# A change to a kernel

A Trainium2 kernel in Tile. Each change is traced through the code before it is run; then its result is given, and at the end why.

## The inputs

From the reference program:

~~~python
D_MODEL = 2048
BATCH = 1
SEQ = 256
DEPTH = 2
GRID_W = 64
CTX_LEN = 256
HD = 64
H_A = 8
D_A = H_A * HD
H_B = 12
HKV_B = 4
D_B = H_B * HD
KV_B = HKV_B * HD
H_C = 6
NOPE_C = 128
ROPE_DIM = 64
QK_C = NOPE_C + ROPE_DIM
V_C = 128
D_C = H_C * V_C
Q_LORA = 768
KV_LORA = 512
D_MIX = D_A + D_B + D_C
N_IN = 3 * D_A + D_B + 2 * KV_B + Q_LORA + KV_LORA + ROPE_DIM + D_MIX
NA_ROWS = 8
NA_COLS = 16
SW_WINDOW = 128
SW_BLOCK = 128
Q_BLOCK = 128
ROPE_BASE = 10000.0
ADA_SCALE = 0.5
EPS = 1e-6
NEG_INF = -1e30
DEPTH_2 = 1
MEM_LEN = 256
SG_CHUNK = 128
SG_GROUPS = 8
SG_WIDTH = D_MODEL // 2
SG_GROUP_DIM = SG_WIDTH // SG_GROUPS
GLA_HEADS = 4
GLA_DK = D_MODEL // 2
GLA_DV = D_MODEL
GLA_HEAD_K = GLA_DK // GLA_HEADS
GLA_HEAD_V = GLA_DV // GLA_HEADS
GLA_GATE_RANK = 16
GLA_TAU = 16.0
GLA_CHUNK = 64
GLA_LOG_DECAY_MIN = -1.0
XA_HEADS = 4
XA_HEAD_DIM = 128
XA_WIDTH = XA_HEADS * XA_HEAD_DIM
D_FF = 5632
CONV_WIDTH = 3
_drawn_inputs = setup_inputs
def setup_inputs(seed=0):
    out = dict(first_inputs(seed))
    for name, value in second_inputs(seed + 1).items():
        if name != "x":
            out[name + "_2"] = value
    return out
def setup_inputs(seed=0):
    import zlib
    import numpy as np
    out = dict(_drawn_inputs(seed))
    spreads = {}
    factors = {'norm_w': 8.0,
     'b_ada': 8.0,
     'qn_a': 8.0,
     'kn_a': 8.0,
     'rpb_a': 8.0,
     'qn_b': 8.0,
     'kn_b': 8.0,
     'sink_b': 8.0,
     'qa_norm': 8.0,
     'kva_norm': 8.0,
     'w_qb': 2.855,
     'qn_c': 8.0,
     'kn_c': 8.0,
     'sg_ln_b_2': 64.0,
     'ffn_conv_b_2': 31.608,
     'pre_norm_mix_2': 7.51,
     'sg_ln_g_2': 8.0,
     'sg_b_2': 8.0,
     'gla_w_gate2_2': 8.0,
     'gla_b_gate_2': 24.45,
     'gla_norm_g_2': 8.0,
     'post_norm_mix_2': 8.0,
     'pre_norm_xa_2': 8.0,
     'mem_norm_g_2': 8.0,
     'post_norm_xa_2': 8.0,
     'pre_norm_ffn_2': 8.0,
     'post_norm_ffn_2': 8.0}
    for name, (base, spread) in spreads.items():
        noise = np.random.default_rng([zlib.crc32(name.encode()), seed]).standard_normal(out[name].shape)
        drawn = base * np.exp(spread * noise) if base else spread * noise
        out[name] = __import__('jax').numpy.asarray(drawn.astype(out[name].dtype))
    for name, factor in factors.items():
        out[name] = (out[name] * factor).astype(out[name].dtype)
    return out
~~~

## The kernel

This version passes the check below. Parts that the changes do not touch are left out, as marked.

~~~python
import math
from contextlib import ExitStack
import numpy as np
import concourse.bass as bass
import concourse.tile as tile
from concourse import mybir
from concourse._compat import with_exitstack
from concourse.masks import make_identity
F32 = mybir.dt.float32
F32R = mybir.dt.float32r
AF = mybir.ActivationFunctionType
# ... lines 12 to 18 stand in the diff
EPS = 1e-6
NEG = -1e30
N_IN = 6208
# ... lines 22 to 26 left out
for _l in range(2):
# ... lines 28 to 30 left out
    _vt(f"gate{_l}", 16)
# ... lines 32 to 53 left out
def constants():
# ... lines 55 to 60 left out
    st = np.clip(qc - 8, 0, 48)
    put("amask", np.where((kc[None] >= st[:, None]) & (kc[None] < st[:, None] + 16), 0.0, NEG))
# ... lines 63 to 72 left out
    same = p[:, None] // 64 == p[None] // 64
# ... lines 74 to 77 left out
_N512 = lambda n, first=0: [[(first + 512 * j, 512)] for j in range(n)]
CHUNKS = {
# ... lines 80 to 96 left out
def packed(name, w):
    rows, chunks = CHUNKS[name]
    out = []
    for ch in chunks:
        x = np.concatenate([w[:, c:c + n] for c, n in ch], axis=1)
        out.append(x.reshape(rows // 256, 2, 128, -1).transpose(0, 2, 1, 3).ravel())
    return np.concatenate(out)
def packed_ada(w):
    x = w[0].reshape(16, 128, 3, D)
    out = [x[:, :, :2, 128 * k0:128 * (k0 + n)].ravel() for k0, n in PARTS]
    for l, a, b in ((0, 2, 3), (1, 0, 2), (1, 2, 3)):
        out.append(w[l][:, a * D:b * D].reshape(4, 512, -1, 128).transpose(0, 2, 3, 1).ravel())
    return np.concatenate(out)
class Weights:
    def __init__(self, ap, name):
        self.ap, self.at, o = ap, {}, 0
        rows, chunks = CHUNKS[name]
        for ch in chunks:
            self.at[tuple(ch)] = o
            o += rows * sum(n for _, n in ch)
    def block(self, k0, pieces):
        n = sum(m for _, m in pieces)
        return n, bass.AP(tensor=self.ap.tensor, offset=self.ap.offset + self.at[tuple(pieces)] + k0 * 128 * n,
                          ap=[[2 * n, 128], [n, 2], [1, n]])
class Act:
    def __init__(self, T, n, make):
        self.T, self.n, self.make, self.per, self.units = T, n, make, 512 // T, []
        self.limit, self.ahead = -(-n // self.per), 1
    def need(self, u):
        while len(self.units) < min(u + 1, self.limit):
            self.units.append(self.make(len(self.units)))
    def part(self, kt, which):
        u = kt // self.per
        self.need(u + self.ahead)
        o = kt % self.per * self.T
        return self.units[u][which][:, o:o + self.T]
    def tok(self, kt, col):
        return tuple(self.part(kt, w)[:, col * 128:col * 128 + 128] for w in (0, 1))
class Pair:
    def __init__(self, a, b):
# ... lines 137 to 154 stand in the diff
        self.sm = ctx.enter_context(tc.tile_pool(name="small", bufs=8))
        self.ps = ctx.enter_context(tc.tile_pool(name="psum", bufs=1, space=bass.MemoryType.PSUM))
# ... lines 157 to 175 left out
    def name(self, n):
        self.nu += 1
        return f"{n}_{self.nu}"
# ... lines 179 to 182 left out
    def B(self, name, tag=None, bufs=2, cols=512, dt=F32):
        return self.bp.tile([128, cols], dt, name=self.name(name), tag=tag or name, bufs=bufs)
    def psum(self, tag, name="p"):
        return self.ps.tile([128, 512], F32, name=self.name(f"{name}{tag}"), tag=tag,
                            bufs={"d": 4, "s": 2, "t": 1, "o": 1}[tag])
    def small(self, n=16):
        return self.sm.tile([128, 16], F32, name=self.name("sm"), tag="s", bufs=40)[:, :n]
# ... lines 190 to 226 stand in the diff
    def rstd(self, ss, n, count):
        nc = self.nc
# ... lines 229 to 232 left out
    def copy(self, out, in_, scale=None):
        nc = self.nc
        self.alt = (self.alt + 1) % 6
        if self.alt:
            if scale is None:
                nc.scalar.activation(out, in_, AF.Copy)
            elif isinstance(scale, float):
# ... lines 240 to 249 left out
    def halves(self, src, new=None):
        hi, lo = (new or self.U)("hi", dt=F32R), (new or self.U)("lo", dt=F32R)
# ... lines 252 to 256 left out
    def weights(self, w, k0, pieces):
        nc = self.nc
        raw = self.str.tile([128, 2, 512], F32, name=self.name("raw"), tag="raw", bufs=3)
# ... lines 260 to 262 left out
        for j in range(2):
            hi = self.str.tile([128, 512], F32R, name=self.name("hi"), tag="hi", bufs=4)
            lo = self.str.tile([128, 512], F32R, name=self.name("lo"), tag="lo", bufs=4)
            self.split(hi[:, :n], lo[:, :n], raw[:, j, :n])
            out.append((hi, lo))
        return out
    def dense(self, act, kts, w, pieces, cols, evac, what="d", skip={}):
# ... lines 270 to 272 left out
        for i in range(0, len(kts), 2):
            ks = kts[i:i + 2]
            wt = self.weights(w, ks[0], pieces)
            for (hi, lo), kt in zip(wt, ks):
                first, last = kt == kts[0], kt == kts[-1]
                for t in cols:
                    xh, xl = act.tok(kt, t)
                    a = slice(skip.get(t, 0), n)
# ... lines 281 to 287 stand in the diff
        nc = self.nc
        T, per, nk = act.T, act.per, act.n
        nt = sum(p[1] for p in pieces) // 128
        banks = [self.psum("d", what) for _ in range(-(-nt // per))]
        for k0 in range(0, nk, 2):
            for j, (hi, lo) in enumerate(self.weights(w, k0, pieces)):
                kt = k0 + j
                xh, xl = act.part(kt, 0), act.part(kt, 1)
                for c in range(nt):
                    s = slice(c * 128, c * 128 + 128)
                    p = banks[c // per][:, c % per * T:c % per * T + T]
                    nc.tensor.matmul(p, lhsT=hi[:, s], rhs=xh, start=kt == 0 and c % per == 0, stop=False,
# ... lines 300 to 306 stand in the diff
        ss, out = self.small(len(tiles)), self.small(1)
        for i, t in enumerate(tiles):
# ... lines 309 to 314 left out
    def unit(self, T, ks, src, gain=None, rb=None, shift=None, new=None):
        nc = self.nc
        n = len(ks) * T
        pt = self.psum("s", "tr")
        for j, kt in enumerate(ks):
            for t in range(T // 128):
                o = j * T + t * 128
                nc.tensor.transpose(pt[:, o:o + 128], src(kt, t), self.ident)
        if gain is None:
            return self.halves(pt[:, :n], new)
        h = self.temp("h")
        for j, kt in enumerate(ks):
            for s in range(T // 256):
                a = slice(j * T + s * 256, j * T + s * 256 + 256)
# ... lines 329 to 335 left out
        return self.halves(h[:, :n], new)
# ... lines 337 to 345 left out
    def normT(self, X, gain, shift=None, ss=None, now=False):
        T = 128 * len(X)
        per = 512 // T
        rb = []
        def row():
            r = [self.rstd(ss[t] if ss else self.sumsq(X[t]), 1, D) for t in range(len(X))]
            rb.append(self.rows(r, self.temp("rb", tag="rb", bufs=2)))
        def make(u):
            if not rb:
                row()
            return self.unit(T, [u * per + i for i in range(per)],
                             lambda kt, t: X[t][kt // 4][:, kt % 4 * 128:kt % 4 * 128 + 128], gain, rb[0], shift)
        if now:
            row()
        return Act(T, NKT, make)
    def scores(self, qk, nk, mask=None, sink=None):
# ... lines 362 to 374 left out
        P = self.temp("P", tag="P", bufs=3)
# ... lines 376 to 389 left out
    def PT(self, nk):
        return [self.temp("PT", tag="PT", bufs=5) for _ in range(nk // 256)]
# ... lines 392 to 401 left out
class Block1(K):
    def silu_c(self):
        nc = self.nc
        self.cv = self.B("cv", bufs=1, cols=32).rearrange("p (s k) -> p s k", s=2)
# ... lines 406 to 413 left out
    def ada_tile(self, l):
        if l not in self.adaT:
            self.adaT[l] = self.B(f"adaT{l}", bufs=1, cols=96).rearrange("p (b s k) -> p b s k", b=3, s=2)
# ... lines 417 to 425 left out
    def ada_pe(self, k0, n, cst, done):
# ... lines 427 to 429 left out
        st = {}
        def step(kt):
            if kt == 0:
                st[0] = self.psum("o", "ada")
            acc = st[0]
# ... lines 435 to 439 left out
            else:
                raws = [self.temp("raw", tag="PT", bufs=5) for _ in range(2)]
# ... lines 442 to 447 left out
        def end():
            sb = self.temp("ada")
            nc.scalar.activation(sb[:, :W], st[0][:, :W], AF.Copy)
# ... lines 451 to 461 left out
    def ada_steps(self, l, b0, nb, streams):
        nc = self.nc
        w, ns, n = self.a["w_ada"], len(streams), 16 * nb
        st = {}
# ... lines 466 to 483 left out
        def end():
# ... lines 485 to 493 left out
    def gate(self, l, s, n):
        nc = self.nc
        t = self.adaT[l]
        pt = self.psum("t", "gate")
        for j in range(4):
            nc.tensor.matmul(pt[:, 128 * j:128 * j + 128],
                             lhsT=t[:, 2, s, 4 * n + j:4 * n + j + 1].to_broadcast([128, 128]),
                             rhs=self.ident, start=True, stop=True, skip_group_check=True)
        g = self.N("G")
        self.copy(g, pt)
        return g
    def rope_tables(self, l):
        nc = self.nc
        self.rt = {}
        vb = self.a["vb64"]
# ... lines 509 to 554 left out
        return self.B(name, tag="N", bufs=8)
    def stacked(self, src, cols, scales, outs, pars, low=None, back=False):
# ... lines 557 to 567 left out
        half = lambda x: slice(64 * x, 64 * x + 64)
# ... lines 569 to 587 left out
        nc.scalar.activation(hi, x, AF.Identity, scale=sc)
        nc.vector.scalar_tensor_tensor(lo, x, sc, hi.bitcast(F32), op0=OP.mult, op1=OP.subtract)
# ... lines 590 to 607 left out
    def layer(self, l, h, hl, hcols, qcols, x_get, x_put):
# ... lines 609 to 612 left out
        T = 128 * len(qcols)
# ... lines 614 to 622 left out
            def f(t, ps, o=0):
                x = N[key, t] = self.N(key)
                self.copy(x[:, o:o + ps.shape[-1]], ps)
# ... lines 626 to 629 left out
        def vb_part(t, ps):
            if ("vb", t // 2) not in V:
                V["vb", t // 2] = self.U("vb")
            self.copy(V["vb", t // 2][:, t % 2 * 256:t % 2 * 256 + 256], ps)
        def cq_part(o):
            def f(t, ps):
                x = self.B("cqx", bufs=4, cols=256) if o == 0 else self.N("cq")
                self.copy(x[:, :ps.shape[-1]], ps)
                N.setdefault(("cq", t), []).append(x[:, :ps.shape[-1]])
            return f
        def ckv_part(o):
            def f(t, ps):
                n = min(512 - o, ps.shape[-1])
                if ("ckv", t) not in N:
                    N["ckv", t] = [self.N("ckv")]
                self.copy(N["ckv", t][0][:, o:o + n], ps[:, :n])
                if n < ps.shape[-1]:
                    N["kpe", t] = self.B("kpe", bufs=4, cols=64)
                    self.copy(N["kpe", t], ps[:, n:])
            return f
        def multi(*fs):
            def f(t, ps):
                o = 0
                for n, g in fs:
                    g(t, ps[:, o:o + n])
                    o += n
# ... lines 656 to 665 left out
        def q_stack(g, key, m, i, cols, scales):
            def go():
                for hd in (2 * m, 2 * m + 1):
                    if T == 512 or hd % 2 == 0:
                        u = self.U("q", dt=F32R)
                    Q[g, hd] = u[:, 512 - T:] if hd % 2 else u[:, :T]
# ... lines 672 to 681 left out
        def norm_b(key, t, nq, nk):
            x = N[key, t]
            xv = normed(x, nq + nk)
            if t < 2:
                o = N[key, t] = self.N("ro")
                ov = o.rearrange("p (n d) -> p n d", n=8)
                if nq:
                    self.rope(ov[:, :nq], xv[:, :nq], "qb", t)
                if nk:
                    self.rope(ov[:, nq:nq + nk], xv[:, nq:], "kb", t)
        gq, gk = self.gains[l, "qb"], self.v(f"kn_b{l}")
        q_sc, k_sc = ([0.125, gq] if both else [0.125]), [None, gk]
        def stages(fs):
            for f in fs:
                self.push(f)
        def attend(job, makes, ms):
            for i, m in enumerate(ms):
                if i + 1 < len(ms):
                    stages(makes[i + 1])
                queue(job, [m])
        lora, kpr, kss = {}, {}, {}
        def lora_norm(seg, cols, gname):
            src = {}
            n = sum(x.shape[-1] for x in N[seg, cols[0]])
            def norm(t):
                xs = N.pop((seg, t))
# ... lines 708 to 717 left out
        def proc_kpe():
            def go(t):
                x = N.pop(("kpe", t))
                kss[t] = self.B("kss", bufs=4, cols=1)
                nc.scalar.activation(self.temp("sq")[:, :64], x, AF.Square, accum_out=kss[t])
                kpr[t] = self.B("kpr", bufs=4, cols=64)
# ... lines 724 to 730 left out
        def job_ab(g, m, s):
            k0, nk, kts = keys(s)
            PTs, P, Hs = {}, {}, {}
            def load(hd, q):
                H = Hs[hd, q] = self.B("H", bufs=4, cols=256)
                Hv = H.rearrange("p (a b) -> p a b", a=4)
                rp = a["rp"]
                for r in range(2):
                    base = ((l * 8 + hd) * 15 + 7 - (2 * q + r)) * 128
                    nc.sync.dma_start(Hv[64 * r:64 * r + 64], bass.AP(tensor=rp.tensor, offset=rp.offset + base,
                                                                      ap=[[1, 64], [128, 4], [1, 64]]))
                nc.gpsimd.tensor_tensor(Hv, Hv, self.c("amask")[:, None, :].to_broadcast([128, 4, 64]), op=OP.add)
            def first(hd, q):
                t = 2 * s + q
                kw = {}
                if (hd, q) in Hs:
                    kw["mask"] = (0, Hs[hd, q])
                if g == "b":
                    kw["sink"] = (self.sink[:, hd:hd + 1], self.nsink[:, hd:hd + 1])
                    if s == 0:
                        kw["mask"] = (128, self.c("bm0")) if t == 0 else (0, self.c("bm1"))
                kv = hd // 3 if g == "b" else hd
                r = slice(kv % 2 * 64, kv % 2 * 64 + 64)
                x, ks = Q[g, hd][:, t * 128:t * 128 + 128], slice(k0, k0 + nk)
                P[hd, q] = self.scores([(x, KK[g, kv][:, ks]), (x[r], KL[g, kv // 2][r, ks])], nk, **kw)
            def second(hd, q):
                if q == 0:
                    PTs[hd] = self.PT(nk)
                self.turn(P.pop((hd, q)), nk, PTs[hd], q)
            def val(hd, kt):
                if g == "a":
                    return V["va", kt][:, hd * 64:hd * 64 + 64]
                o = kt % 2 * 256 + hd // 3 * 64
                return V["vb", kt // 2][:, o:o + 64]
            def end():
# ... lines 766 to 770 left out
                else:
                    self.copy(y, po)
# ... lines 773 to 781 stand in the diff
            st, P = {}, {}
            def first(q):
                tt = slice((2 * s + q) * 128, (2 * s + q) * 128 + 128)
                ks = slice(k0, k0 + nk)
                r = slice(po, po + 64)
                x, y, z = ([p[:, tt] for p in Q["c", hd]], [p[:, ks] for p in KK["c", hd]], Q["cr", hd][:, tt])
                P[q] = self.scores([(x[0], y[0]), *([(x[0], y[1]), (x[1], y[0])] if len(x) == 2 else []),
                                    (z, KK["cr", hd][:, ks]), (z[r], KL["cr", j][r, ks])], nk)
            def second(q):
                if q == 0:
                    st[0] = self.PT(nk)
                self.turn(P.pop(q), nk, st[0], q)
            def end():
                vs = [V[kt // 2, j][:, kt % 2 * 256 + hd % 2 * 128:kt % 2 * 256 + hd % 2 * 128 + 128] for kt in kts]
                p = self.values([(0, st[0], vs)], nk)
                ct = 10 + hd
# ... lines 798 to 805 stand in the diff
                    u = ct0 // per + i
                    if u * per >= 10:
                        Zu[u] = self.U("Z")
                        nc.scalar.activation(Zu[u], p, AF.Silu)
                        continue
# ... lines 811 to 814 left out
            self.side_rate = self.rates["z"]
            self.denseT(hl, w_in, [(4160 + 128 * ct0, 512)], evac, what=f"L{l}z")
        def dn(pieces, cols, evac, what, skip={}):
            self.side_rate = self.rates[what]
            self.dense(h if cols == hcols else hl, KTS, w_in, pieces, cols, evac, what=f"L{l}{what}", skip=skip)
        def queue(job, ms):
            for m in ms:
                for s in streams:
                    job(m, s)
# ... lines 824 to 826 left out
        def group_a():
            makes = []
            for m in range(4):
                q = q_stack("a", f"a{m // 2}", m, m % 2 * 2, qcols, a_sc[0])
                makes.append([q, k_stack("a", f"a{m // 2}", m, 4 + m % 2 * 2, a_sc[1])])
# ... lines 832 to 837 left out
        if both:
            self.first_products(h, w_in, [([(1024, 512)], to_va, lambda t: V["va", t]),
# ... lines 840 to 843 left out
            dn([(2560, 512)], hcols, multi((256, vb_part), (256, cq_part(0))), "vb")
# ... lines 845 to 852 left out
            dn([(3072, 512)], hcols, cq_part(256), "cq")
            lora_norm("cq", qcols, "qa_norm")
            dn([(3584, 288)], hcols, ckv_part(0), "ckv")
            dn([(3872, 288)], hcols, ckv_part(288), "ckv")
            lora_norm("ckv", hcols, "kva_norm")
# ... lines 858 to 861 left out
        else:
            dn([(2816, 256)], qcols, cq_part(0), "cq")
            dn([(1024, 512)], hcols, to_va, "va")
# ... lines 865 to 867 left out
            dn([(2304, 512)], hcols, multi((256, to_nat("kb")), (256, vb_part)), "kb")
            self.urge([lambda t=t: norm_b("kb", t, 0, 4) for t in hcols])
            dn([(3584, 288)], hcols, ckv_part(0), "ckv")
            dn([(3872, 288)], hcols, ckv_part(288), "ckv")
            lora_norm("ckv", hcols, "kva_norm")
            proc_kpe()
            self.urge([k_stack("b", "kb", i, 2 * i, k_sc) for i in range(2)])
            for i in range(2):
                dn([(1536 + 384 * i, 384)], qcols, to_nat(f"qb{i}"), "qb")
                makes = [[q_stack("b", f"qb{i}", 3 * i + k, 2 * k, qcols, q_sc)] for k in range(3)]
                self.urge([lambda t=t, i=i: norm_b(f"qb{i}", t, 6, 0) for t in qcols], makes[0])
                attend(jb, makes, range(3 * i, 3 * i + 3))
            dn([(3072, 512)], qcols, cq_part(256), "cq")
            lora_norm("cq", qcols, "qa_norm")
# ... lines 882 to 889 left out
        def r_stack(kind, j, src, cols, scales):
            def go():
                if kind == "q":
                    u = [self.U("q", dt=F32R) for _ in range(T // 256)]
                    outs, low = [u[0][:, :T], u[-1][:, 512 - T:]], None
                    Q["cr", 2 * j], Q["cr", 2 * j + 1] = outs
                else:
                    outs, low = [self.U("k", dt=F32R) for _ in range(2)], self.U("kl", dt=F32R)
# ... lines 898 to 903 left out
        def c_q(j):
            self.dense(lora["cq"], list(range(6)), wq, [(384 * j, 384)], qcols, to_nat("qc"), what=f"L{l}qc")
            src = {}
            xs = {t: N.pop(("qc", t)) for t in qcols}
# ... lines 908 to 921 left out
        def c_k(j):
# ... lines 923 to 930 left out
            self.dense(lora["ckv"], list(range(4)), wk, [(512 * j, 512)], hcols, evac, what=f"L{l}kc")
            src = {}
            xs = {t: N.pop(("kc", t)) for t in hcols}
# ... lines 934 to 938 left out
                for i in range(2):
                    nc.vector.tensor_scalar(x[:, 256 + 64 * i:320 + 64 * i], kpr[t], r[:, i:i + 1], None, op0=OP.mult)
# ... lines 941 to 947 stand in the diff
            c_k(j)
# ... lines 949 to 955 stand in the diff
            return self.halves(Yu[u])
        act = Act(T, NKT, gated)
        act.ahead = 0
        w_out = self.w(f"w_out{l}")
        xo, G_, ss = {}, {}, {}
        self.side_rate = self.rates["out"]
# ... lines 962 to 967 stand in the diff
                xo[t, j] = x_put(t, j)
                (nc.vector if j == 3 else nc.gpsimd).tensor_tensor(xo[t, j], src, tmp, op=OP.add)
                if j == 0:
                    ss[t] = self.small(4)
                nc.scalar.activation(self.temp("sq"), xo[t, j], AF.Square, accum_out=ss[t][:, j:j + 1])
                if both and s == 0:
# ... lines 974 to 980 stand in the diff
        for t in qcols:
            tot[t] = self.small(1)
            nc.vector.tensor_reduce(tot[t], ss[t], op=OP.add, axis=AX.X)
        return [[xo[t, j] for j in range(4)] for t in qcols], [tot[t] for t in qcols]
    def first_products(self, h, w, chunks):
        h.limit = 0
        def steps(i):
            k0, n = PARTS[i]
            def done():
                h.limit = k0 + n
                h.need(k0 + 1)
            return self.ada_pe(k0, n, self.cst, done)
        for f in steps(0):
            f()
        self.side_rate = self.rates["first"]
        for i, (k0, n) in enumerate(PARTS):
# ... lines 997 to 1008 stand in the diff
            self.bp = es.enter_context(tc.tile_pool(name="blk1", bufs=1))
            self.dram = es.enter_context(tc.tile_pool(name="dram", bufs=1, space=bass.MemoryType.DRAM))
            X = []
            for nm in ("x", "ctx"):
                for t in range(2):
                    X.append([self.U("x0") for _ in range(4)])
# ... lines 1015 to 1017 left out
            gt = self.B("gt", bufs=1, cols=8)
            for l in range(2):
                for i, (n, k, sc) in enumerate((("qn_a", "qa", 0.125), ("qn_b", "qb", 0.125),
# ... lines 1021 to 1026 left out
            self.cst = self.B("cstat", tag="cb").rearrange("p (k m) -> p k m", m=32)
# ... lines 1028 to 1032 left out
            h = self.normT(X, *mod(0, 0), now=True)
            self.spill = self.dram.tile([256, D], F32, name="x1d")
            def xget(l):
                def f(t, j):
                    u = self.B("xo", tag="raw2", bufs=3)
                    src = (a["x" if t < 2 else "ctx"][0], self.spill)[l]
                    nc.gpsimd.dma_start(u, src[t % 2 * 128:t % 2 * 128 + 128, j * 512:j * 512 + 512])
                    return u
# ... lines 1041 to 1047 stand in the diff
            hl.need(0)
            hc = self.normT(X[2:], *mod(1, 1), ss=ss[2:])
# ... lines 1050 to 1057 stand in the diff
class Block2(Block1):
    def bcast(self, off, n, new):
        vb = self.a["vb"]
        out = []
        for j in range(0, n, 512):
            t = new("row")
            self.nc.gpsimd.dma_start(t, bass.AP(tensor=vb.tensor, offset=vb.offset + off + j, ap=[[0, 128], [1, 512]]))
            out.append(t)
# ... lines 1066 to 1068 left out
    def post(self, X, off, out=None):
# ... lines 1070 to 1072 left out
        ss = [self.small(4) for _ in range(2)]
        def evac(j):
            def f(t, ps):
                nc.scalar.activation(self.temp("sq"), ps, AF.Square, accum_out=ss[t][:, j:j + 1])
                y[t, j] = self.U("y")
                nc.vector.tensor_mul(y[t, j], ps, g[j])
            return f
        def close():
            s2 = [self.small(4) for _ in range(2)]
            tot = []
            rs = []
            for t in range(2):
                s1 = self.small(1)
                nc.vector.tensor_reduce(s1, ss[t], op=OP.add, axis=AX.X)
                rs.append(self.rstd(s1, 1, D))
            for j in range(4):
                for t in range(2):
                    nc.vector.scalar_tensor_tensor(X[t][j], y[t, j], rs[t], X[t][j], op0=OP.mult, op1=OP.add)
                    if out is None:
                        nc.scalar.activation(self.temp("sq"), X[t][j], AF.Square, accum_out=s2[t][:, j:j + 1])
                    else:
                        nc.sync.dma_start(out[0, t * 128:t * 128 + 128, j * 512:j * 512 + 512], X[t][j])
            if out is None:
                for t in range(2):
                    tot.append(self.small(1))
# ... lines 1098 to 1100 left out
    def mixer(self, X, ss):
# ... lines 1102 to 1108 left out
        self.bp = es.enter_context(self.tc.tile_pool(name="mixa", bufs=1))
        glr, la, vs = {}, {}, {}
        gT = self.B("gT", bufs=1, cols=256)
        nc.vector.memset(gT[:32], 1.0)
        g2 = self.B("g2", bufs=1, cols=1024)
        nc.gpsimd.dma_start(g2[0:16, :], a["gla_w_gate2_2"])
        nc.gpsimd.dma_start(g2[16:17, :], a["gb"])
        sgw = self.B("sgw", bufs=1, cols=1024).rearrange("p (g t) -> p g t", g=8)
# ... lines 1117 to 1119 left out
        sgb = self.B("sgb", bufs=1, cols=1024)
        nc.gpsimd.dma_start(sgb[0:1, :], a["sgb"])
        def vs_part(j, o):
            def f(t, ps):
                if (t, j) not in vs:
                    vs[t, j] = self.U("vs")
                nc.scalar.activation(vs[t, j][:, o:o + ps.shape[-1]], ps, AF.Gelu)
            return f
        def e_first(t, ps):
            glr[t] = self.B(f"glr{t}", bufs=1, cols=16)
# ... lines 1130 to 1136 left out
        def decay(t, j):
# ... lines 1138 to 1140 left out
            l, e = self.B("la", tag="m", bufs=4), self.U("e")
# ... lines 1142 to 1152 left out
        self.push(rank)
        for f in (decay, decay2):
            for t in T2:
                for j in range(2):
                    self.push(lambda f=f, t=t, j=j: f(t, j))
        self.dense(h, KTS, w, [(1784, 264)], T2, vs_part(1, 248), what="vs")
        ec, en, eb = {}, {}, {}
        dec = self.B("dec", bufs=1, cols=32).rearrange("p (d c) -> p d c", d=8)
        def exps(ch):
            u, o = ch // 2, ch % 2 * 256
            if o == 0:
                ec[u], en[u], eb[u] = self.U("ec"), self.U("en"), self.U("eb")
            pt = self.psum("s", "ex")
            for t in T2:
                nc.tensor.matmul(pt[:, t * 256:t * 256 + 256], lhsT=la[t, ch // 4][:, ch % 4 * 128:ch % 4 * 128 + 128],
                                 rhs=self.cs[:, CS["tri"][0]:CS["tri"][0] + 256], start=True, stop=True,
                                 skip_group_check=True)
            pv = pt.rearrange("p (t k q) -> p k t q", t=2, k=2)
# ... lines 1171 to 1180 stand in the diff
        def sg_norm(t):
            sm = self.small(4)
# ... lines 1183 to 1193 left out
        def sg_mix(u):
# ... lines 1195 to 1203 left out
            sT[u] = self.B("sT", tag="m", bufs=4)
            self.copy(sT[u], pt)
        for t in T2:
            self.push(lambda t=t: sg_norm(t))
        for u in range(4):
            self.push(lambda u=u: sg_mix(u))
        V = {}
        def e_v(j):
            def f(t, ps):
                V[t, j] = self.U("v")
                self.copy(V[t, j], ps)
# ... lines 1215 to 1217 left out
        self.flush()
# ... lines 1219 to 1231 left out
        def gla(hd):
            qa, ka, kb = ec[hd], en[hd], eb[hd]
            at = self.B("gat")
            st = {}
            def inner():
                p = st[0] = self.psum("s", "gla")
# ... lines 1238 to 1242 left out
                for t in T2:
                    for d in range(2):
                        o = d * 256 + t * 128
                        nc.tensor.matmul(p[0:64, 256 + t * 64:320 + t * 64], lhsT=kb[:, o:o + 64],
# ... lines 1247 to 1251 left out
                for d in range(2):
                    o = d * 256
                    nc.scalar.activation(kb[:, o:o + 64], kb[:, o:o + 64], AF.Identity, scale=dec[:, 2 * hd + d, 1:2])
                    nc.scalar.activation(qa[:, o + 192:o + 256], qa[:, o + 192:o + 256], AF.Identity,
                                         scale=dec[:, 2 * hd + d, 2:3])
            def cross():
                p = self.psum("s", "glx")
                for d in range(2):
                    o = d * 256
                    nc.tensor.matmul(p[:, 0:128], lhsT=kb[:, o:o + 128], rhs=qa[:, o + 128:o + 256], start=d == 0,
                                     stop=d == 1)
                self.copy(at[:, 128:256], p[:, 0:128])
            def values(half):
                po = self.psum("o", "glv")
                for i in range(2):
                    c = slice((2 * half + i) * 128, (2 * half + i) * 128 + 128)
                    nc.tensor.matmul(po[:, i * 256:i * 256 + 256], lhsT=V[0, hd][:, c], rhs=at[:, 0:256], start=True,
                                     stop=False, skip_group_check=True)
                    nc.tensor.matmul(po[:, i * 256 + 128:i * 256 + 256], lhsT=V[1, hd][:, c], rhs=at[:, 256:384],
                                     start=False, stop=True, skip_group_check=True)
                O[hd, half] = self.U("o")
                nc.vector.tensor_copy(O[hd, half], po)
                st["sq", half] = self.B("osq")
                nc.scalar.activation(st["sq", half], O[hd, half], AF.Square)
            def norm():
                pn = self.psum("t", "gln")
                for t in T2:
                    for i in range(4):
                        o = i % 2 * 256 + t * 128
                        nc.tensor.matmul(pn[:, t:t + 1], lhsT=st["sq", i // 2][:, o:o + 128], rhs=self.ones[:, 0:1],
                                         start=i == 0, stop=i == 3, skip_group_check=True)
                r = self.rstd(pn[:, 0:2], 2, 512)
                st["r"] = r
            def scale():
                r = self.rows([st["r"][:, t:t + 1] for t in T2], self.B("or", bufs=1, cols=256))
# ... lines 1287 to 1289 left out
            self.push(inner, cross, lambda: values(0), lambda: values(1), norm, scale)
        for hd in range(4):
            gla(hd)
        ya, yb = [], []
        for c in range(2):
            def e_u(banks):
                for b, p in enumerate(banks):
# ... lines 1297 to 1299 left out
                    ya.append(self.halves(x))
            self.denseT(h, w, [(512 * c, 512)], e_u, what="u")
        self.flush()
        for c in range(4):
            def e_og(banks):
                for b, p in enumerate(banks):
# ... lines 1306 to 1308 left out
                    yb.append(self.halves(x))
# ... lines 1310 to 1315 left out
        for n in range(4):
            sg = {}
            def e_m(i):
                def f(banks):
                    for b, p in enumerate(banks):
                        sg[i, b] = self.B("sig", bufs=4)
                        nc.scalar.activation(sg[i, b], p, AF.Sigmoid)
                return f
            def e_p(i):
                def f(banks):
                    for b, p in enumerate(banks):
                        nc.vector.tensor_mul(sg[i, b], p, sg[i, b])
                        if i:
                            x = sg[0, b]
                            nc.vector.tensor_add(x, x, sg[1, b])
                            new = None if n == 0 else lambda name, dt: self.B(name, tag="mT", bufs=12, dt=dt)
                            mT.append(self.halves(x, new))
# ... lines 1333 to 1340 left out
        for u in range(8):
            self.push(lambda u=u: M.need(u))
        for j in range(4):
            self.dense(act, KTS, self.w("w_out_2"), [(512 * j, 512)], T2, ev(j), what="wo2")
        self.flush()
        es.close()
        return close(), M
    def memory(self):
        X = []
        for t in range(2):
            X.append([self.U("mem") for _ in range(4)])
# ... lines 1352 to 1354 left out
    def cross(self, X, ss, M):
# ... lines 1356 to 1359 left out
        def e_k(banks):
            for p in banks:
                Kt.append(self.U("xk"))
                self.copy(Kt[-1], p)
        def e_q(banks):
            for p in banks:
                Q.append(self.U("xq"))
# ... lines 1367 to 1374 left out
        def job(hd, q):
            P = {}
            b = hd % 2 * 256
            def first():
                P[0] = self.scores([(Q[hd // 2][:, b + q * 128:b + q * 128 + 128], Kt[hd // 2][:, b:b + 256])], 256)
            def second():
# ... lines 1381 to 1387 stand in the diff
        self.dense(M, KTS, self.w("xa_wv_2"), [(0, 512)], T2, e_v, what="xv")
        self.flush()
        units = []
        for u in range(2):
# ... lines 1392 to 1396 left out
            units.append(self.halves(x))
# ... lines 1398 to 1402 left out
    def ffn(self, X, ss, out):
# ... lines 1404 to 1406 left out
        for b in range(22):
            def evac(banks):
                c = {}
                for g, p in enumerate(banks):
                    c[g] = self.B("cv", bufs=4)
# ... lines 1412 to 1421 left out
                new = (lambda name, dt: self.B(name, tag="act", bufs=16, dt=dt)) if b < 8 else None
                units.append(self.halves(c[0], new))
            self.denseT(h, self.w("ffn_w_up_2"), [(256 * b, 256), (DFF + 256 * b, 256)], evac, what="up")
        ev, close = self.post(X, 2 * D, out)
        act = Act(256, 44, units.__getitem__)
        for j in range(4):
# ... lines 1428 to 1434 stand in the diff
            self.ffn(X, ss, out)
def host_arrays(inp):
    f = {k: np.asarray(v) for k, v in inp.items()}
    col = lambda v: v.reshape(-1, 128).T
    dup = lambda v: np.concatenate([v, v]).reshape(128, 1)
    vt = {}
    for l in range(2):
        b = f["b_ada"][l].reshape(3, D)
        vt[f"norm{l}"], vt[f"shift{l}"], vt[f"scale{l}"] = col(f["norm_w"][l]), col(b[0]), col(b[1])
        vt[f"gate{l}"] = col(b[2])
# ... lines 1445 to 1471 left out
    out["vb"] = np.concatenate([f["post_norm_mix_2"][0], f["post_norm_xa_2"][0], f["post_norm_ffn_2"][0],
# ... lines 1473 to 1496 left out
~~~

## The check

Each version is built for the chip and then run in the instruction-level simulator with its race detector on. The run must end, and the outputs must be finite and agree with the reference within bounds. A version can fail by a data race, a semaphore race, a deadlock, NaN or inf, wrong values, a read of memory that it has not written, or a refusal by the build. The simulator fills memory that was never written with NaN and refuses most reads of bytes that still belong to an earlier tile. Tile gives a tile its slot at its first write; tiles of one tag take their slots in the order in which the code first writes them, while other ready work may be reordered; a deadlock over slots is found when the kernel is built. The race detector takes semaphore waits and drains, with what follows from them, as order. Queue order serves between TensorE's matmuls and transposes, except in the row-tile case below; on another engine it does not order a compute instruction's write after an earlier compute instruction's read, whatever the distance. It also counts as data races, when nothing orders them, two engines on one PSUM bank and 32-partition quadrant, reads included; two matmuls from different row tiles of one tiling mode into one bank and quadrant; and two Pool instructions in which different Q7 cores both read or both write the same 16 partitions, the cores being counted from each operand's start partition. A wait on an engine's compute instruction covers its earlier compute instructions. Most reads of SBUF or PSUM bytes last written under another tensor's name are refused, padding included.

## Change 1, to the kernel above

~~~diff
--- before.py
+++ after.py
@@ -12,7 +12,6 @@
 OP = mybir.AluOpType
 AX = mybir.AxisListType
 UNITS = 50
-HOLD = 3
 FIRST = 24
 D = 2048
 NKT = D // 128
@@ -137,18 +136,17 @@
         self.a, self.b = a, b
     def tok(self, kt, col):
         return self.a.tok(kt, col) if col < 2 else self.b.tok(kt, col - 2)
-def wait():
-    pass
 class K:
-    rate = urate = 1.0
+    every, spaced, gap = 1.7, 1.3, 1.3
+    hold, after, lag, lag2, ahead = 6.0, 2.5, 3.5, 1.0, 2.5
     nparts = 1, 1
-    lag, lag2 = (wait,), ()
     def __init__(self, ctx, tc, a):
         self.tc, self.nc, self.a = tc, tc.nc, a
         nc = self.nc
-        self.jobs, self.running, self.credit = [], [], 0.0
-        self.urgent, self.asked, self.done, self.ucredit = [], 0, 0, 0.0
+        self.jobs, self.running, self.next = [], [], 0.0
+        self.urgent, self.asked, self.unext = [], 0, 0.0
         self.side, self.side_rate, self.side_credit = [], 0.0, 0.0
+        self.now = 0.0
         self.const = ctx.enter_context(tc.tile_pool(name="const", bufs=1))
         self.str = ctx.enter_context(tc.tile_pool(name="stream", bufs=3))
         self.up = ctx.enter_context(tc.tile_pool(name="units", bufs=1))
@@ -190,37 +188,52 @@
     def push(self, *stages):
         self.jobs.append((self.asked, list(stages)))
     def urge(self, first, then=()):
-        new = [*first, *([wait] * HOLD if then else []), *then]
-        self.urgent += new
-        self.asked += len(new)
-    def advance(self, start=True):
-        if start and self.jobs and self.jobs[0][0] <= self.done:
-            self.running.append(self.jobs.pop(0)[1])
+        self.asked += 1
+        self.urgent.append([self.now, [*first, *([self.hold, *then, self.after] if then else [])], self.asked])
+    def free(self):
+        return self.jobs and (not self.urgent or self.urgent[0][2] > self.jobs[0][0])
+    def serve(self):
+        for u in self.urgent:
+            while u[1] and self.now >= max(u[0], self.unext):
+                f = u[1].pop(0)
+                if isinstance(f, float):
+                    u[0] = self.now + f
+                    self.unext = min(self.unext, self.now)
+                else:
+                    self.unext = max(self.unext, self.now - self.spaced) + self.spaced
+                    f()
+            u[0] = max(u[0], self.now) if not u[1] else u[0]
+        self.urgent = [u for u in self.urgent if u[1] or u[0] > self.now]
         for j in self.running:
-            j.pop(0)()
-        self.running = [j for j in self.running if j]
-    def hurry(self):
-        self.urgent.pop(0)()
-        self.done += 1
-    def tick(self):
-        self.ucredit = min(self.ucredit + self.urate, len(self.urgent))
-        while self.ucredit >= 1:
-            self.ucredit -= 1
-            self.hurry()
-        self.credit = min(self.credit + self.rate, 2.0)
-        while self.credit >= 1:
-            self.credit -= 1
-            self.advance()
-        self.side_credit += self.side_rate
+            self.proceed(j)
+        while self.free() and self.now >= self.next:
+            self.next = max(self.next, self.now - self.every) + self.every
+            self.running.append([self.now, self.jobs.pop(0)[1]])
+            self.proceed(self.running[-1])
+        self.running = [j for j in self.running if j[1]]
+    def proceed(self, j):
+        while j[1] and self.now >= j[0]:
+            f = j[1].pop(0)
+            if isinstance(f, float):
+                j[0] = self.now + f
+            else:
+                j[0] = self.now + (self.gap if j[1] and not isinstance(j[1][0], float) else 0.0)
+                f()
+    def tick(self, dt):
+        self.now += dt
+        self.serve()
+        self.side_credit += self.side_rate * dt
         while self.side_credit >= 1:
             self.side_credit -= 1
             if self.side:
                 self.side.pop(0)()
     def flush(self):
-        while self.urgent:
-            self.hurry()
-        while self.jobs or self.running:
-            self.advance()
+        while self.urgent or self.jobs or self.running:
+            t = [j[0] for j in self.running] + [max(u[0], self.unext) if u[1] else u[0] for u in self.urgent]
+            if self.free():
+                t.append(self.next)
+            self.now = max(self.now, min(t))
+            self.serve()
     def flush_side(self, left=0):
         while len(self.side) > left:
             self.side.pop(0)()
@@ -281,7 +294,7 @@
                     nc.tensor.matmul(ps[t][:, a], lhsT=xh, rhs=hi[:, a], start=first, stop=False)
                     nc.tensor.matmul(ps[t][:, a], lhsT=xh, rhs=lo[:, a], start=False, stop=False)
                     nc.tensor.matmul(ps[t][:, a], lhsT=xl, rhs=hi[:, a], start=False, stop=last)
-                self.tick()
+                    self.tick(3 * (a.stop - a.start) / 2400)
         for t in cols:
             evac(t, ps[t][:, skip.get(t, 0):n], *([skip[t]] if t in skip else []))
     def denseT(self, act, w, pieces, evac, what="e"):
@@ -300,7 +313,7 @@
                                      skip_group_check=True)
                     nc.tensor.matmul(p, lhsT=hi[:, s], rhs=xl, start=False, stop=False, skip_group_check=True)
                     nc.tensor.matmul(p, lhsT=lo[:, s], rhs=xh, start=False, stop=kt == nk - 1, skip_group_check=True)
-                self.tick()
+                self.tick(3 * nt * T / 2400)
         evac(banks)
     def sumsq(self, tiles):
         nc = self.nc
@@ -773,9 +786,9 @@
                 ready.add((m if g == "a" else 4 + m, s))
             for hd in (2 * m, 2 * m + 1):
                 for q in range(2):
-                    st = [lambda hd=hd, q=q: load(hd, q), wait] if g == "a" and s == 0 else []
-                    st += [lambda hd=hd, q=q: first(hd, q), *self.lag, lambda hd=hd, q=q: second(hd, q)]
-                    self.push(*st, *([*self.lag2, end] if hd % 2 and q else []))
+                    st = [lambda hd=hd, q=q: load(hd, q), self.ahead] if g == "a" and s == 0 else []
+                    st += [lambda hd=hd, q=q: first(hd, q), self.lag, lambda hd=hd, q=q: second(hd, q)]
+                    self.push(*st, *([self.lag2, end] if hd % 2 and q else []))
         def job_c(hd, s):
             k0, nk, kts = keys(s)
             j, po = hd // 2, hd % 2 * 64
@@ -798,8 +811,8 @@
                 o = ct % per * T + 256 * s
                 nc.vector.tensor_mul(Y(ct)[:, 256 * s:256 * s + 256], p, Zu[ct // per][:, o:o + 256])
                 ready.add((ct, s))
-            self.push(lambda: first(0), *self.lag, lambda: second(0))
-            self.push(lambda: first(1), *self.lag, lambda: second(1), *self.lag2, end)
+            self.push(lambda: first(0), self.lag, lambda: second(0))
+            self.push(lambda: first(1), self.lag, lambda: second(1), self.lag2, end)
         def z_chunk(ct0):
             def evac(banks):
                 for i, p in enumerate(banks):
@@ -941,7 +954,6 @@
             g = self.v(f"kn_cn{l}")
             self.urge([lambda t=t: norm(t) for t in hcols],
                       self.toT(pairs(src, 2), hcols, [g, g], c_put("k", j), np_) + [r_stack("k", j, src, hcols, [None])])
-        self.urate = 2.0
         for j in range(3):
             self.side_rate = self.rates["c"]
             c_q(j)
@@ -949,7 +961,6 @@
             queue(job_c, (2 * j, 2 * j + 1))
             if not both and j < 2:
                 z_chunk(4 * j)
-        self.urate = 1.0
         def gated(u):
             if u * per >= 10:
                 self.flush()
@@ -962,6 +973,8 @@
         for j in range(4):
             def evac(t, ps):
                 s = t // 2
+                if (s, j) not in G_:
+                    self.flush()
                 tmp = self.temp("ot")
                 nc.vector.tensor_tensor(tmp, ps, G_[s, j], op=OP.mult)
                 src = x_get(t, j)
@@ -974,7 +987,7 @@
                     nc.gpsimd.dma_start(self.spill[t * 128:t * 128 + 128, j * 512:j * 512 + 512], xo[t, j])
             self.flush_side(self.side_later)
             for s in streams:
-                G_[s, j] = self.gate(l, s, j)
+                self.push(lambda s=s, j=j: G_.update({(s, j): self.gate(l, s, j)}))
             for cols in ([0, 1], [2, 3]) if both and j == 3 else [qcols]:
                 self.dense(act, KTS, w_out, [(512 * j, 512)], cols, evac, what=f"L{l}out")
         tot = {}
@@ -997,12 +1010,12 @@
             if i + 1 < len(PARTS):
                 for f in steps(i + 1):
                     self.push(f)
-            self.rate = FIRST / (n * len(chunks))
+            self.every = n * len(chunks) * 2.56 / FIRST
             for pieces, put, dst in chunks:
                 evac = put if i == 0 else lambda t, ps: self.nc.vector.tensor_add(dst(t), dst(t), ps)
                 self.dense(h, list(range(k0, k0 + n)), w, pieces, [0, 1, 2, 3], evac, what="L0first")
             self.flush()
-        self.rate = 1.5
+        self.every = 1.7
     def block1(self):
         nc, a, tc = self.nc, self.a, self.tc
         with ExitStack() as es:
@@ -1041,7 +1054,7 @@
                 return f
             self.side = self.ada_steps(0, 2, 1, [0, 1]) + self.ada_steps(1, 0, 2, [0, 1])
             self.side_later = 64
-            self.rates = dict(first=0.0, vb=0.5, b=0.5, z=0.5, cq=0.5, ckv=0.5, c=0.0, out=0.5)
+            self.rates = dict(first=0, vb=0.2, b=0.2, z=0.2, cq=0.2, ckv=0.2, c=0, out=0.2)
             X, ss = self.layer(0, h, h, [0, 1, 2, 3], [0, 1, 2, 3], xget(0), lambda t, j: self.U("x1"))
             self.flush_side()
             hl = self.normT(X[:2], *mod(1, 0), ss=ss[:2])
@@ -1050,8 +1063,8 @@
             self.rope_tables(1)
             self.side = self.ada_steps(1, 2, 1, [0])
             self.side_later = 0
-            self.rates = dict(cq=0.15, va=0.15, a=0.15, kb=0.15, ckv=0.15, qb=0.15, z=0.15, c=0.15, out=0.15)
-            self.rate = 1.0
+            self.rates = dict(cq=0.06, va=0.06, a=0.06, kb=0.06, ckv=0.06, qb=0.06, z=0.06, c=0.06, out=0.06)
+            self.every = 1.7
             X, ss = self.layer(1, Pair(hl, hc), hl, [0, 1, 2, 3], [0, 1], xget(1),
                                lambda t, j: self.U("x2"))
         return X, ss
@@ -1171,10 +1184,7 @@
             for dst, k, sc in ((ec, 0, 1.0), (en, 0, -1.0), (eb, 1, 1.0)):
                 nc.scalar.activation(dst[u][:, o:o + 256].rearrange("p (t q) -> p t q", t=2), pv[:, k], AF.Exp, scale=sc)
             nc.vector.tensor_copy(dec[:, ch], ec[u][:, o:o + 256].rearrange("p (c q) -> p c q", c=4)[:, :, 63])
-        for _ in range(14):
-            self.push(wait)
-        for ch in range(8):
-            self.push(lambda ch=ch: exps(ch))
+        self.push(18.0, *[lambda ch=ch: exps(ch) for ch in range(8)])
         self.dense(h, KTS, w, [(1024, 512)], T2, vs_part(0, 0), what="vs")
         lg = self.bcast(3 * D, 1024, lambda n: self.B(n, tag="ln", bufs=4))
         lb = self.bcast(3 * D + 1024, 1024, lambda n: self.B(n, tag="ln", bufs=4))
@@ -1381,7 +1391,7 @@
                 if q == 0:
                     PT[hd] = self.PT(256)
                 self.turn(P[0], 256, PT[hd], q)
-            self.push(first, second)
+            self.push(first, self.lag, second)
         for hd in range(4):
             for q in T2:
                 job(hd, q)
@@ -1428,7 +1438,7 @@
             self.dense(act, list(range(44)), self.w("ffn_w_down_2"), [(512 * j, 512)], [0, 1], ev(j), what="down")
         close()
     def block2(self, X, ss, out):
-        self.rate = 1.0
+        self.every = 1.3
         ss, M = self.mixer(X, ss)
         ss = self.cross(X, ss, M)
         with self.tc.tile_pool(name="ffn", bufs=1) as self.bp:
~~~

### Trace

1. The diff, hunk by hunk.
- `HOLD` and `wait` go; delays become floats (`hold`, `after`, `lag`, `lag2`, `ahead`, `gap`, `every`, `spaced`) on a trace-time clock `self.now`.
- `urge`, `free`, `serve`, `proceed`, `tick`, `flush` are rewritten: Python-level emission order only, no tile shapes.
- `dense`: `tick` moves inside the `for t in cols` loop; PSUM tag "d", stream tags raw/hi/lo.
- `denseT`: `tick(3 * nt * T / 2400)` per kt.
- `job_ab`, `job_c`: float delays; tags H (4), P (3), PT (5), PSUM "s" (2), "o" (1).
- `urate` lines removed.
- Out projection: `gate` is pushed as a job, `evac` flushes if `G_` lacks the key; PSUM "t", tag N (8).
- `first_products`: `every` replaces `rate`; `ada_pe` steps, `h.limit`.
- Side rates rescaled by 0.4.
- `mixer`: one job `18.0, exps(0..7)`; `la`, ec/en/eb, `dec`.
- `cross`: lag of 3.5 between `first` and `second`; tags P, PT.
- `block2`: `every = 1.3`.

2. Clock. A 512-column `dense` tick is 1536/2400 = 0.64; four columns give 2.56 per kt, two give 1.28. `denseT` with nt = 4 gives 2.56 for T = 512 and 1.28 for T = 256. Side rate 0.2 × 2.56 = 0.51 against the earlier 0.5 per kt; 0.06 × 2.56 = 0.15. The side pace is about the same, and `flush_side` still drains it.

3. Does `flush` end? With `urgent` non-empty its times are in `t`; with it empty, `free()` is true whenever jobs exist. `now` jumps to the minimum and `serve` pops at least one item or removes a finished urgent entry (`u[0] > self.now` false). Each trip makes progress. All delays are written as floats (`18.0`, `6.0`, `3.5`), so `isinstance(f, float)` catches them.

4. Do jobs still follow their urgent work? `free` needs `self.urgent[0][2] > self.jobs[0][0]`. Entries are in increasing order of `asked`, so a job with `asked` = k starts only once every entry numbered ≤ k is gone, the same gate as `jobs[0][0] <= self.done`. That closes job against urgent.

5. Urgent entries are no longer one FIFO: `for u in self.urgent` lets entry 2 run during entry 1's `hold` of 6.0. Layer 1: entry A is `norm_b("kb", t, 0, 4)` without `then`, and entry `k_stack("b","kb",...)` follows two `dn` calls later. `unext` is shared and earlier entries are visited first, so without a hold the order stays FIFO. In group c, `c_q(j)` and `c_k(j)` each keep their own `src` dict; `first` fills it and `then` reads it within one entry. The lines of `lora_norm` that set `lora[seg]` are left out. Interleaving changes the order in which tiles are taken.

6. Tag P, `bufs=3`, attention jobs. Starts are at least `every` = 1.7 apart on average: `next = max(next, now - every) + every`. With `next` stale the first start sets `next = now`, so a second job starts in the same `serve`: a burst of two. Run in `flush`: starts at 0, 0, 1.7, 3.4; seconds at 3.5, 3.5, 5.2. At time 3.4 the fourth `first` is emitted while `second` of job 0 (3.5) has not been emitted. Four P tiles are then live in program order against three slots.

7. Is that a deadlock? The fourth P is written after its score matmuls in PSUM "s"; its write waits for release of P0, whose readers are the `turn` of job 0, emitted later. Tile may reorder other ready work, so `turn(0)` can run first if it needs no tile of a tag that the stalled work holds. The stalled `first(3)` holds one "s" bank, whose release needs the P write. The body of `turn` is left out; it transposes P through PSUM into PT. If it uses "s", the second of two slots is free once `first(2)` has written P2, which has a slot. So `turn(0)` gets a bank, releases P0, and four in flight resolves.

8. Five in flight: `cross`, `every` = 1.3 and the new lag 3.5. Eight jobs are pushed, then `dense(... xa_wv ...)` ticks 0.64 at a time. `next` is stale, so jobs 0 and 1 start at 0.64 (`next` = 0.64, then 1.94), job 2 at 2.56 (`next` 3.24), job 3 at 3.84 (`next` 4.54). Seconds 0 and 1 are due at 4.14 and run at 4.48, ahead of job 4 at 5.12 (`next` 5.84). Live firsts peak at four before 4.48. At 5.12: jobs 2, 3, 4 are live. Second 2 is due 6.06 and runs at 6.4 before job 5 starts, since `running` is served first; `next` 7.14. Job 6 starts at 7.68 after second 3 (due 7.34). Live count stays three. The only excess is one, at 3.84, which step 7 resolves if `turn` has a free bank; with tag "t" it is independent of "s" too. PT: 256 keys give one tile per head, four heads in five slots.

9. PT in block 1: nk = 512 gives two tiles per head; `end` follows the last `second` by 1.0, and the next pair's first `second` comes about 1.7 later. A pair holds four of five. After a burst or a job with `ahead` = 2.5 (s = 0, nk 512) followed by s = 1 jobs without it, the s = 1 seconds come earlier: job 4 starts 1.7 after job 3, its second at +5.2 against job 3's second at +6.0 and end at +7.0; job 5's second at +6.9. nk = 256 takes one tile: five live, exactly the limit; job 6's second at +8.6 follows `end`. In layer 1 every "a" job has `ahead`. P in that overlap: jobs 2, 3 live over [0.8, 4.3], [2.5, 6.0]; jobs 4, 5, 6 from 1.7, 3.4, 5.1; job 1 over [-0.9, 2.6]. At 3.4 jobs 2, 3, 4, 5 are live: four, one excess. At 5.1: 3, 4, 5, 6: four. No fifth on this count. The `raws` of `ada_pe` share PT but belong to `first_products`.

10. H, `bufs=4`: live from `load` to `first`, 2.5; at most three live.

11. `exps`. The decay jobs: `rank`, four `decay`, four `decay2`, starts 1.3 apart after a burst of two. The `exps` job is queued behind them, so it starts after all single-stage jobs have run, then waits 18.0; `la[t, ch // 4]` is complete. Eight stages end 18 + 9.1 later; the `self.flush()` ahead of `gla` drains them before `ec[hd]` is read. `decay2(t,j)` starts after `decay(t,j)` by queue order.

12. `gate`. `flush_side(self.side_later)` precedes the push, so the gate third of `adaT[l]` is written before the job reads it. `G_[s, j]` is read in `evac` only after the flush guard. The side is left at 64 items at most, or at 0, and may tick on; layer 1's side is empty, and layer 0's remainder writes `adaT[1]`. `gate` holds "t" only inside its own stage.

13. `first_products`: the 16 steps of one part are separate jobs started in order, accumulate in the single "o" bank, and `self.flush()` closes each part before `h.limit` is needed.

14. Ticks inside the column loop emit job matmuls between open "d" groups, on other banks; Tile supplies the semaphores, and no manual wait is removed.

15. Weighing. No race, unwritten read or illegal operand appears in the printed lines. The remaining exposure is a slot deadlock at build from four live P tiles on three slots, with exact fit on PT; steps 7 to 9 find an excess of one that reordering can absorb, with `turn` and `scores` partly left out. The riskiest new access is `G_[s, j]`, closed by `if (s, j) not in G_: self.flush()`. The forecast is a pass, with deadlock the main alternative.

Verdict before the run: it passes the check (chance of passing: 57 in 100).

### Result

The version deadlocked.

~~~text
DeadlockException: Deadlock detected!
Tile exs_5008_19640 (needed by I-19641, InstMatmult from kernel.py::1180) is waiting for a slot of tag 's' of pool 'psum' (bufs=2); all of that tag's slots are held by sgs_4999_19599, sgs_5006_19626.
Tile sT_5000_19608 (needed by I-19609, InstActivation from kernel.py::251) is waiting for a slot of tag 'm' of pool 'mixa' (bufs=4); all of that tag's slots are held by la_4874_19110, la_4882_19139, la_4890_19168, la_4898_19197.
Tile vd_5099_20024 (needed by I-20036, InstMatmult from kernel.py::294) is waiting for a slot of tag 'd' of pool 'psum' (bufs=4); all of that tag's slots are held by vd_4973_19514, vd_4974_19515, vd_5055_19842, vd_5056_19843.
Tile hi_5112_20072 (needed by I-20074, InstActivation from kernel.py::261) is waiting for a slot of tag 'hi' of pool 'stream' (bufs=4); all of that tag's slots are held by hi_5102_20028, hi_5104_20032, hi_5107_20050, hi_5109_20054.
Tile raw_5126_20136 (needed by I-20137, InstDMACopy from kernel.py::274) is waiting for a slot of tag 'raw' of pool 'stream' (bufs=3); all of that tag's slots are held by raw_5111_20070, raw_5116_20092, raw_5121_20114.
If the tiles on a line above must be live at the same time, raise bufs= for their tag or give some of them another tag.
  line 1503, in kernel: with _tile.TileContext(nc) as tc:
~~~

## Trying a fix

The "m" line says `sT` waits while four `la` tiles hold all slots; the "s" line says `exs` waits while two `sgs` banks, taken by `sg_mix`, hold both. The change turned eight queued `exps` jobs into one job of 18.0 plus seven gaps of 1.3, about 27.1; the next `dense` lasts 16 × 1.28 = 20.48, so the single-stage `sg_norm` and `sg_mix` jobs overtake it. `sT` needs `la` released by `exps`, which needs "s". The repair must emit every `exps` before `sg_mix`: separate jobs queued just ahead of `sg_norm` do so, the `dense` supplying the delay. Similarly, a likely stale `next` starts two `gla` jobs together, so `osq` goes head 0, head 1, head 0 in two slots; both `values` need one stage.

~~~diff
--- before.py
+++ after.py
@@ -1185,5 +1185,4 @@
                 nc.scalar.activation(dst[u][:, o:o + 256].rearrange("p (t q) -> p t q", t=2), pv[:, k], AF.Exp, scale=sc)
             nc.vector.tensor_copy(dec[:, ch], ec[u][:, o:o + 256].rearrange("p (c q) -> p c q", c=4)[:, :, 63])
-        self.push(18.0, *[lambda ch=ch: exps(ch) for ch in range(8)])
         self.dense(h, KTS, w, [(1024, 512)], T2, vs_part(0, 0), what="vs")
         lg = self.bcast(3 * D, 1024, lambda n: self.B(n, tag="ln", bufs=4))
@@ -1214,4 +1213,6 @@
             sT[u] = self.B("sT", tag="m", bufs=4)
             self.copy(sT[u], pt)
+        for ch in range(8):
+            self.push(lambda ch=ch: exps(ch))
         for t in T2:
             self.push(lambda t=t: sg_norm(t))
@@ -1298,5 +1299,5 @@
                     o = O[hd, i // 2][:, i % 2 * 256:i % 2 * 256 + 256]
                     nc.vector.scalar_tensor_tensor(o, o, self.v("gng", i), r, op0=OP.mult, op1=OP.mult)
-            self.push(inner, cross, lambda: values(0), lambda: values(1), norm, scale)
+            self.push(inner, cross, lambda: (values(0), values(1)), norm, scale)
         for hd in range(4):
             gla(hd)
~~~

Single-stage jobs start in queue order, so all `la` readers are emitted before the first `sT`, and each `exps` empties its own bank. Fourteen starts at 1.3 fit within the next 20.48 of `dense`. Merged `values` give one head both `osq` slots, and its `norm` frees them for the next. No tile or space is added. The remaining risks are overlapping `gat` tiles and four live `P` tiles in `cross`, whose `turn` is left out. Chance of passing: 77 in 100.

The patched version passed the check.

The run confirms that the reported cycle is gone; the patched version was not run on a chip. The patch cures the fault and gives up the 18.0 pause, now tied to the `dense`, and the `gap` of 1.3 between the two `values` stages. "must emit every `exps` before `sg_mix`" is too strong: ch 0 to 3 already free two `la`. The `osq` hunk guesses at left-out lines and was not tested alone; the fit of fourteen starts into "the next 20.48" also rests on a left-out `dense` call.

## Why change 1 failed

The deciding rule is the check's own: tiles of one tag are first written in the order in which the code writes them, so reordering cannot let an `exps` bank pass a `sg_mix` bank emitted earlier. Before the change, 14 waits and eight `exps` were separate single-stage jobs, and the queue's first-in, first-out order put them all ahead of `sg_mix`.

On a chip. The build stops while the instructions are being ordered, so no program exists and nothing reaches a chip.

The trace in hindsight. Step 11 checked the jobs ahead of `exps` and its consumer: "the `self.flush()` ahead of `gla` drains them before `ec[hd]` is read." It assumed that nothing pushed between `exps` and that flush depends on `exps`, and no step visited `sg_norm` and `sg_mix`, pushed in that window. The printed `self.B("la", tag="m", bufs=4)` and `self.B("sT", tag="m", bufs=4)` share a tag, and `serve` shows that a float in a running job does not block `self.jobs`. The PSUM tag in `sg_mix` is left out, but the inversion on "m" was visible.

"18 + 9.1" is nominal; on 0.64 ticks each gap of 1.3 becomes 1.92, so the seven gaps take 13.44. Step 2's "The side pace is about the same" holds for four columns of 512; over two, 0.06 × 1.28 gives 0.08 per `kt` against 0.15 before, which has no part in this deadlock. Step 15 ranked tag P as the exposure; the message does not name P, and the patched version passes with `lag` and P's `bufs=3` unchanged.

To carry over. When a delay moves from placeholder jobs in a queue into one running job, list the jobs pushed afterwards that can now be emitted first. For each, check whether it takes a slot of a tag that only the delayed stages release, and whether it meanwhile holds slots, in PSUM or SBUF, that those stages need; the two together can close a cycle.
